# A change to a kernel

A Trainium2 kernel in Tile for eight cores. Each change is traced through the code before it is run; then its result is given, and at the end why.

## The inputs

From the reference program:

~~~python
D_MODEL = 1024
BATCH = 1
SEQ = 512
DEPTH = 1
GLA_HEADS = 4
GLA_DK = D_MODEL // 8
GLA_DV = D_MODEL // 4
GLA_GATE_RANK = 16
GLA_TAU = 16.0
GLA_CHUNK = 64
GLA_K_WIDTH = GLA_HEADS * GLA_DK
GLA_V_WIDTH = GLA_HEADS * GLA_DV
ATT_GROUPS = ((128, 1), (512, 4), (2048, 16))
ATT_HEADS_PER_GROUP = 8
ATT_HEAD_DIM = 64
ATT_BLOCK = 128
ROT_DIM = ATT_HEAD_DIM // 4
ROPE_THETA = 500000.0
ATT_QKV_WIDTH = len(ATT_GROUPS) * ATT_HEADS_PER_GROUP * ATT_HEAD_DIM
ATT_OUT_WIDTH = ATT_HEADS_PER_GROUP * ATT_HEAD_DIM
IN_SPLIT_SIZES = (GLA_K_WIDTH, GLA_K_WIDTH, GLA_V_WIDTH, GLA_V_WIDTH, GLA_GATE_RANK,
                  ATT_QKV_WIDTH, ATT_QKV_WIDTH, ATT_QKV_WIDTH, D_MODEL, D_MODEL)
IN_WIDTH = sum(IN_SPLIT_SIZES)
N_EXPERTS = 32
TOP_K = 4
EXPERT_FF = D_MODEL
SWIGLU_LIMIT = 7.0
SWIGLU_ALPHA = 1.702
MOE_BLOCK = 128
EPS = 1e-5
kernel_name = 'hybrid_gla_dilated_attn_moe'
_drawn_inputs = setup_float32
def setup_float32(seed: int = 0) -> dict:
    key = jax.random.key(0)
    ks = jax.random.split(key, 17)
    def nrm(k, shape, scale):
        return jax.random.normal(k, shape, jnp.float32) * scale
    return {
        'x': nrm(ks[0], (BATCH, SEQ, D_MODEL), 1.0),
        'norm_mix_g': 1.0 + nrm(ks[1], (DEPTH, D_MODEL), 0.02),
        'w_in': nrm(ks[2], (DEPTH, D_MODEL, IN_WIDTH), D_MODEL ** -0.5),
        'gla_gate_up': nrm(ks[3], (DEPTH, GLA_GATE_RANK, GLA_K_WIDTH), GLA_GATE_RANK ** -0.5),
        'gla_gate_bias': nrm(ks[4], (DEPTH, GLA_K_WIDTH), 0.1),
        'gla_norm_g': 1.0 + nrm(ks[5], (DEPTH, GLA_DV), 0.02),
        'w_branch_gla': nrm(ks[6], (DEPTH, GLA_V_WIDTH, D_MODEL), GLA_V_WIDTH ** -0.5),
        'w_branch_att': nrm(ks[7], (DEPTH, ATT_OUT_WIDTH, D_MODEL), ATT_OUT_WIDTH ** -0.5),
        'w_mix_out': nrm(ks[8], (DEPTH, D_MODEL, D_MODEL), D_MODEL ** -0.5),
        'norm_ffn_g': 1.0 + nrm(ks[9], (DEPTH, D_MODEL), 0.02),
        'router_w': nrm(ks[10], (DEPTH, D_MODEL, N_EXPERTS), D_MODEL ** -0.5),
        'router_b': nrm(ks[11], (DEPTH, N_EXPERTS), 0.01),
        'expert_w_gate_up': nrm(ks[12], (DEPTH, N_EXPERTS, D_MODEL, 2 * EXPERT_FF), D_MODEL ** -0.5),
        'expert_b_gate_up': nrm(ks[13], (DEPTH, N_EXPERTS, 2 * EXPERT_FF), 0.01),
        'expert_w_down': nrm(ks[14], (DEPTH, N_EXPERTS, EXPERT_FF, D_MODEL), EXPERT_FF ** -0.5),
        'expert_b_down': nrm(ks[15], (DEPTH, N_EXPERTS, D_MODEL), 0.01),
        'norm_final_g': 1.0 + nrm(ks[16], (D_MODEL,), 0.02),
    }
def setup_float32(seed=0):
    import zlib
    import numpy as np
    out = dict(_drawn_inputs(seed))
    spreads = {}
    factors = {'expert_b_gate_up': 8.0, 'expert_b_down': 8.0, 'norm_final_g': 2.859}
    for name, (base, spread) in spreads.items():
        noise = np.random.default_rng([zlib.crc32(name.encode()), seed]).standard_normal(out[name].shape)
        drawn = base * np.exp(spread * noise) if base else spread * noise
        out[name] = jnp.asarray(drawn.astype(out[name].dtype))
    for name, factor in factors.items():
        out[name] = (out[name] * factor).astype(out[name].dtype)
    return out
def setup_inputs():
    return {k: jnp.asarray(v).astype(jnp.bfloat16) for k, v in setup_float32(0).items()}
~~~

## The kernel

This version passes the check below.

~~~python
import numpy as np
import ml_dtypes
from concourse import mybir
import concourse.bass as bass
BF = mybir.dt.bfloat16
F32 = mybir.dt.float32
FH = mybir.dt.float16
A = mybir.AluOpType
AF = mybir.ActivationFunctionType
RG = [list(range(8))]
EPS = 1e-5
CAP = 96
ALLC = ("core_a", "core_b", "hbm")
def input_shard_spec():
    return {
        "gla_gate_up": (None, None, ("core_a", "core_b")),
        "gla_gate_bias": (None, ("core_a", "core_b")),
        "gla_norm_g": (None, "hbm"),
        "w_branch_gla": (None, None, ALLC),
        "w_branch_att": (None, None, ALLC),
        "w_mix_out": (None, ALLC, None),
        "expert_w_gate_up": (None, ALLC, None, None),
        "expert_b_gate_up": (None, ALLC, None),
        "expert_w_down": (None, ALLC, None, None),
    }
def _tables():
    bf = ml_dtypes.bfloat16
    ident = np.eye(128, dtype=np.float32)
    ii = np.arange(128)
    NEG = -1e30
    q, k = ii[:, None], ii[None, :]
    g0 = np.concatenate([np.where(k >= q, 0.0, NEG), np.where(k <= q, 0.0, NEG)], 1)
    def dil(d):
        off = np.where((q - k) % d == 0, 0.0, NEG)
        dg = np.where(((q - k) % d == 0) & (k <= q), 0.0, NEG)
        return np.concatenate([off, off, off, dg], 1)
    masks = np.concatenate([g0, dil(4), dil(16)], 1)
    j, i = ii[:, None], ii[None, :]
    glam = ((j // 64 == i // 64) & (j <= i)).astype(np.float32)
    ustrict = (j < i).astype(np.float32)
    rot = np.zeros((128, 128), np.float32)
    for h in range(2):
        for m in range(8):
            rot[h * 64 + m + 8, h * 64 + m] = 1
            rot[h * 64 + m, h * 64 + m + 8] = 1
    cb = np.concatenate([rot, glam, ustrict, masks], 1).astype(bf)
    ident = ident.astype(bf)
    inv = 500000.0 ** (-np.arange(8, dtype=np.float32) * (2.0 / 16))
    ang = (np.arange(512, dtype=np.float32)[:, None] * inv[None, :]).astype(np.float32)
    c, s = np.cos(ang).T, np.sin(ang).T
    C = np.ones((64, 512), np.float32)
    S = np.zeros((64, 512), np.float32)
    C[0:8] = c
    C[8:16] = c
    S[0:8] = -s
    S[8:16] = s
    ct = np.tile(C, (2, 1)).astype(np.float16)
    st = np.tile(S, (2, 1)).astype(np.float32)
    return ident, cb, ct, st
def kernel(tc, ins, outs):
    nc = tc.nc
    out = outs[0]
    id_np, cb_np, ct_np, st_np = _tables()
    id_d = nc.inline_tensor(id_np, name="id_tab")
    cb_d = nc.inline_tensor(cb_np, name="cb_tab")
    ct_d = nc.inline_tensor(ct_np, name="ct_tab")
    st_d = nc.inline_tensor(st_np, name="st_tab")
    pid = nc.sync.partition_id()
    hid = pid // 2
    oth = nc.s_assert_within(pid + 1 - 2 * (pid - 2 * hid), 0, 7)
    w_in = ins["w_in"]
    def dma(o, i):
        return nc.sync.dma_start(out=o, in_=i)
    def tt(o, a, b, op, eng=None):
        return (eng or nc.vector).tensor_tensor(out=o, in0=a, in1=b, op=op)
    def ts(o, i, s1, op0, s2=None, op1=None, eng=None):
        kw = {} if op1 is None else dict(op1=op1)
        return (eng or nc.vector).tensor_scalar(out=o, in0=i, scalar1=s1, scalar2=s2, op0=op0, **kw)
    def stt(o, a, s, b, op0, op1, **kw):
        return nc.vector.scalar_tensor_tensor(out=o, in0=a, scalar=s, in1=b, op0=op0, op1=op1, **kw)
    def act(o, i, f, **kw):
        return nc.scalar.activation(out=o, in_=i, func=f, **kw)
    def mm(o, l, r, st, sp, **kw):
        return nc.tensor.matmul(o, lhsT=l, rhs=r, start=st, stop=sp, **kw)
    def exch(out_, in_, **kw):
        with tc.collective(replica_groups=RG, shared_outs=[out_], sems=1) as cc:
            (s,) = cc.sems
            inc = cc.remote_dma_broadcast_einops(out_, in_, remote_sem=s, **kw)
            cc.wait_inc(s, inc, acquire=[out_])
    import contextlib
    es = contextlib.ExitStack()
    with es:
        cst = es.enter_context(tc.sbuf_pool(name="cst", bufs=1))
        wp = es.enter_context(tc.sbuf_pool(name="wp", bufs=3))
        pe_cm = tc.sbuf_pool(name="pe", bufs=1)
        pe = pe_cm.__enter__()
        psa = es.enter_context(tc.psum_pool(name="psa", bufs=4))
        pool = [psa]
        def ps(shape=(128, 512), dt=F32):
            return pool[0].tile(list(shape), dt, tag="ps", name="ps")
        def bank(tag, bufs, esz):
            n = 2048 if tag == "t2" else {"b8": 8192, "b4": 4096, "t1": 1024}[tag]
            def f(shape, dt, name):
                return cst.tile(shape, dt, tag=tag, bufs=bufs, name=name)
            return f
        b8 = bank("b8", 2, 0)
        b4 = bank("b4", 4, 0)
        t2 = bank("t2", 5, 0)
        t1 = bank("t1", 3, 0)
        ones = cst.tile([128, 128], BF, name="ones")
        nc.vector.memset(ones[:], 1.0)
        xT = pe.tile([128, 8, 512], FH, name="xT")
        rmask = pe.tile([128, 512], BF, name="rmask")
        nc.vector.memset(rmask[:], 1.0)
        nc.vector.memset(rmask[:].rearrange("p (c i) -> p c i", i=64)[:, :, 0:1], 0.0)
        def warm(rhs, n):
            p = ps()
            for i in range(n):
                mm(p[:, 0:rhs.shape[-1]], ones[:], rhs, True, True)
        ident = cst.tile([128, 128], BF, name="ident")
        dma(ident[:], id_d[:])
        x_sb = pe.tile([128, 4, 1024], BF, name="x_sb", offset=0)
        for b in range(4):
            dma(x_sb[:, b, :], ins["x"][0, b * 128:(b + 1) * 128, :])
        vr = pe.tile([26, 128], BF, name="vr")
        dma(vr[0:8, :], ins["norm_mix_g"][0].rearrange("(k p) -> k p", p=128))
        dma(vr[8:16, :], ins["norm_ffn_g"][0].rearrange("(k p) -> k p", p=128))
        dma(vr[16:24, :], ins["norm_final_g"].rearrange("(k p) -> k p", p=128))
        dma(vr[24:25, :], ins["gla_gate_bias"][0:1, :])
        dma(vr[25:26, :], ins["gla_norm_g"][0:1, :])
        c128 = pid * 128
        c64 = pid * 64
        def wload(dst, off, n):
            dma(dst, w_in[0, :, bass.ds(off, n)].rearrange("(k p) n -> p k n", p=128))
        R1 = 16384
        wV = pe.tile([128, 8, 464], BF, name="wV", offset=R1)
        wA = [pe.tile([128, 8, 128], BF, name="wA%d" % i, offset=R1 + 7424 + 2048 * i) for i in range(8)]
        R2 = R1 + 7424 + 16384
        wload(wA[0][:, :, 0:64], c64 + 3088, 64)
        wload(wA[0][:, :, 64:128], c64 + 3600, 64)
        wload(wV[:, :, 448:464], 3072, 16)
        wload(wV[:, :, 192:320], c128 + 1024, 128)
        wload(wV[:, :, 320:448], oth * 128 + 1024, 128)
        for g in range(3):
            wload(wV[:, :, g * 64:(g + 1) * 64], c64 + (6160 + g * 512), 64)
        wload(wA[1][:, :, 0:64], c64 + 4624, 64)
        wload(wA[1][:, :, 64:128], c64 + 5136, 64)
        cb = cst.tile([128, 128], BF, name="ustr")
        rg = pe.tile([128, 256], BF, name="rg")
        dma(rg[:], cb_d[:, 0:256])
        rot, glam = rg[:, 0:128], rg[:, 128:256]
        ct = pe.tile([128, 512], FH, name="ct")
        dma(ct[:], ct_d[:])
        st = pe.tile([128, 512], F32, name="st")
        dma(st[:], st_d[:])
        wload(wA[2][:, :, 0:64], c64 + 4112, 64)
        wload(wA[2][:, :, 64:128], c64 + 5648, 64)
        gup = pe.tile([16, 128], BF, name="gup")
        dma(gup[:], ins["gla_gate_up"][0])
        wload(wA[3][:], hid * 128, 128)
        wload(wA[4][:], hid * 128 + 512, 128)
        masks = pe.tile([128, 1280], BF, name="masks")
        dma(masks[:], cb_d[:, 384:384 + 1280])
        mslice = lambda g, n: masks[:, {0: 256, 1: 768, 2: 1280}[g] - n:{0: 256, 1: 768, 2: 1280}[g]]
        wload(wA[5][:], c128 + 2048, 128)
        wload(wA[6][:], c128 + 7696, 128)
        wload(wA[7][:], c128 + 8720, 128)
        xo = pe.tile([64, 1024], BF, name="xo")
        dma(xo[:], ins["x"][0, bass.ds(c64, 64), :])
        wbg = t2([128, 8, 128], BF, "wbg")
        dma(wbg[:], ins["w_branch_gla"][0].rearrange("(s p) n -> p s n", p=128))
        wba = t2([64, 8, 128], BF, "wba")
        dma(wba[:], ins["w_branch_att"][0].rearrange("(s p) n -> p s n", p=64))
        wmix = t2([128, 1024], BF, "wmix")
        dma(wmix[:], ins["w_mix_out"][0])
        ustr = cb
        dma(ustr[:], cb_d[:, 256:384])
        rw_b = cst.tile([128, 8, 32], BF, name="rw_b")
        dma(rw_b[:], ins["router_w"][0].rearrange("(k p) n -> p k n", p=128))
        rb_b = cst.tile([64, 32], BF, name="rb_b")
        dma(rb_b[:], ins["router_b"][0:1, :].broadcast_to([64, 32]))
        bdn = cst.tile([32, 1024], BF, name="bdn")
        dma(bdn[:], ins["expert_b_down"][0])
        br = pe.tile([32, 256], BF, name="br")
        dma(br[:], ins["expert_b_gate_up"][0].rearrange("e (t n) -> (e t) n", n=256))
        def wsrc(e, i):
            return ins["expert_w_gate_up"][0, e, :, i * 1024:(i + 1) * 1024] if i < 2 else ins["expert_w_down"][0, e]
        def wtile(pool_, e, i, gate=None):
            t = pool_.tile([128, 8, 1024], BF, tag="w", name="w")
            src = wsrc(e, i)
            for q in range(4):
                if gate is not None:
                    nc.gpsimd.tensor_copy(t[0:1, 2 * q, 0:1], gate)
                dma(t[:, 2 * q:2 * q + 2], src[q * 256:(q + 1) * 256].rearrange("(k p) n -> p k n", p=128))
            return t
        wt = {}
        order = [(e, i) for e in range(4) for i in range(3)]
        for e, i in order[:3]:
            wt[e, i] = wtile(wp, e, i)
        identh = cst.tile([128, 128], FH, name="identh")
        mh1 = cst.tile([128, 1], F32, name="mh1")
        nc.vector.memset(mh1[:], -0.5)
        epst = cst.tile([128, 1], F32, name="epst")
        nc.vector.memset(epst[:], EPS)
        nc.scalar.preload_act_table_set("natural_log_exp_and_others")
        ssq = cst.tile([128, 4], F32, name="ssq")
        rss, xss, pts = [], [None] * 4, [None] * 4
        def x_sq(b):
            junk = pe.tile([128, 1024], BF, name="junk%d" % b, offset=12288 + 2048 * (b % 2))
            if b == 0:
                stt(junk[:], x_sb[:, b, :], 1.0, x_sb[:, b, :], A.mult, A.mult, accum_out=ssq[:, b:b + 1])
            else:
                act(junk[:], x_sb[:, b, :], AF.Square, accum_out=ssq[:, b:b + 1])
        def x_ts(b):
            rs = cst.tile([128, 1], F32, name="rs", bufs=4)
            ts(rs[:], ssq[:, b:b + 1], 1.0 / 1024, A.mult, EPS, A.add)
            nc.gpsimd.tensor_tensor(out=rs[:], in0=rs[:], in1=mh1[:], op=A.pow)
            rss.append(rs)
        def x_xs(b):
            xs = pe.tile([128, 1024], FH, name="xs%d" % b, offset=8192 + 2048 * (b % 2))
            ts(xs[:], x_sb[:, b, :], rss[b][:, 0:1], A.mult)
            p = ps(shape=(128, 1024), dt=FH)
            for k in range(8):
                nc.tensor.transpose(p[:, k * 128:(k + 1) * 128], xs[:, k * 128:(k + 1) * 128], identh[:])
            pts[b] = p
        def x_ev(b):
            pv = pts[b][:].rearrange("p (k j) -> p k j", k=8)
            tt(xT[:, 0:5, b * 128:(b + 1) * 128], pv[:, 0:5, :], gmix[:, 0:5].unsqueeze(2).broadcast_to([128, 5, 128]), A.mult)
            for k in range(5, 8):
                act(xT[:, k, b * 128:(b + 1) * 128], pv[:, k, :], AF.Copy, scale=gmix[:, k:k + 1])
        ET = mybir.EngineType
        with tc.manual_schedule(engines={ET.PE, ET.DVE, ET.Activation}):
            warm(rmask[:], 14)
            nc.vector.tensor_copy(identh[:], ident[:])
            for b in range(4):
                x_sq(b)
            p = ps(dt=BF)
            nc.tensor.transpose(p[:, 0:26], vr[:], ident[0:26, 0:26])
            vec = cst.tile([128, 26], F32, name="vec")
            gmix, gffn, gfin, gbias, gng = vec[:, 0:8], vec[:, 8:16], vec[:, 16:24], vec[:, 24:25], vec[:, 25:26]
            x_ts(0)
            x_ts(1)
            x_xs(0)
            nc.vector.tensor_copy(vec[:], p[:, 0:26])
            warm(rmask[:], 2)
            x_xs(1)
            x_ts(2)
            x_ev(0)
            warm(rmask[:], 2)
            x_xs(2)
            x_ts(3)
            x_ev(1)
            warm(rmask[:], 3)
            x_xs(3)
            x_ev(2)
            warm(rmask[:], 4)
            x_ev(3)
        def proj(t):
            p = ps()
            for k in range(8):
                mm(p[:], wA[t][:, k, :], xT[:, k, :], k == 0, k == 7)
            return p
        roped = [None] * 3
        lows = [None] * 3
        def rope_tile(t):
            p = proj(t)
            raw = pe.tile([128, 512], FH, name="raw", bufs=2)
            nc.scalar.copy(raw[:], p[:])
            p2 = ps()
            mm(p2[:], rot, raw[:], True, True)
            o = pe.tile([128, 512], FH, name="ro%d" % t)
            ta = pe.tile([128, 512], FH, name="ta")
            tt(o[:], raw[:], ct[:], A.mult, eng=nc.gpsimd)
            tt(ta[:], p2[:], st[:], A.mult)
            tt(o[:], o[:], ta[:], A.add)
            lo = pe.tile([64, 512], FH, name="lo%d" % t)
            nc.scalar.copy(lo[:], o[64:128, :])
            roped[t], lows[t] = o, lo
        rope_tile(0)
        avt = pe.tile([128, 4, 192], FH, name="avt")
        gvt = pe.tile([128, 4, 256], FH, name="gvt")
        glt = pe.tile([128, 4, 16], FH, name="glt")
        for b in range(4):
            p = ps()
            for k in range(8):
                mm(p[:, 0:464], xT[:, k, b * 128:(b + 1) * 128], wV[:, k, :], k == 0, k == 7)
            nc.vector.tensor_copy(glt[:, b, :], p[:, 448:464])
            nc.scalar.copy(avt[:, b, :], p[:, 0:192])
            nc.scalar.copy(gvt[:, b, :], p[:, 192:448])
        p = ps(dt=FH)
        for b in range(4):
            nc.tensor.transpose(p[0:16, b * 128:(b + 1) * 128], glt[:, b, :], identh[:])
        glrT = pe.tile([16, 512], FH, name="glrT", offset=12288)
        nc.vector.tensor_copy(glrT[:], p[0:16, :])
        zp = ps()
        mm(zp[:], gup[:], glrT[:], True, True)
        s32 = lambda name, i: pe.tile([128, 512], F32, name=name, offset=2048 * i)
        za, zm, bcs, e1, e2 = s32("za", 0), s32("zm", 1), s32("bcs", 2), s32("e1", 3), s32("e2", 4)
        act(za[:], zp[:], AF.Abs, bias=gbias)
        act(za[:], za[:], AF.Exp, scale=-1.0)
        act(za[:], za[:], AF.Ln, bias=1.0)
        ts(zm[:], zp[:], gbias, A.add, 0.0, A.min)
        tt(zm[:], zm[:], za[:], A.subtract)
        nc.vector.tensor_tensor_scan(out=bcs[:], data0=rmask[:], data1=zm[:], initial=0.0, op0=A.mult, op1=A.add)
        lnb = cst.tile([128, 1], F32, name="lnb")
        nc.vector.memset(lnb[:], float(np.log(128.0 ** -0.5)))
        dec = pe.tile([128, 8], F32, name="dec")
        act(e2[:], bcs[:], AF.Exp, scale=-1.0 / 16)
        act(dec[:], bcs[:].rearrange("p (c i) -> p c i", i=64)[:, :, 63], AF.Exp, scale=1.0 / 16)
        act(e1[:], bcs[:], AF.Exp, scale=1.0 / 16, bias=lnb[:, 0:1])
        rope_tile(1)
        rope_tile(2)
        qT = [roped[0][0:64, :], lows[0][:], roped[2][0:64, :]]
        kT = [roped[1][0:64, :], lows[1][:], lows[2][:]]
        qe = pe.tile([128, 512], BF, name="qe")
        ke = pe.tile([128, 512], BF, name="ke")
        kd = pe.tile([128, 512], BF, name="kd")
        ysa = pe.tile([64, 512], FH, name="ysa")
        oh = []
        def gla_k():
            p = proj(4)
            tt(ke[:], p[:], e2[:], A.mult)
            tt(kd[:].rearrange("p (c i) -> p c i", i=64), ke[:].rearrange("p (c i) -> p c i", i=64),
               dec[:].unsqueeze(2).broadcast_to([128, 8, 64]), A.mult)
            p = proj(3)
            tt(qe[:], p[:], e1[:], A.mult)
        def gla_state():
            p = ps(dt=BF)
            for b in range(4):
                nc.tensor.transpose(p[:, b * 128:(b + 1) * 128], kd[:, b * 128:(b + 1) * 128], ident[:])
            kdt = pe.tile([128, 4, 128], BF, name="kdt")
            nc.scalar.copy(kdt[:].rearrange("p b n -> p (b n)"), p[:])
            atp = ps()
            for b in range(4):
                s = slice(b * 128, (b + 1) * 128)
                mm(atp[:, s], ke[:, s], qe[:, s], True, True)
            at = pe.tile([128, 512], BF, name="at")
            tt(at[:].rearrange("p (b i) -> p b i", b=4), atp[:].rearrange("p (b i) -> p b i", b=4),
               glam.unsqueeze(1).broadcast_to([128, 4, 128]), A.mult)
            sprev = None
            up = [None, None]
            stb = pe.tile([128, 7, 256], BF, name="stb", offset=12288)
            for n in range(7):
                h0 = (n % 2) * 64
                if n % 4 < 2:
                    up[n % 2] = ps()
                pn = up[n % 2][:, (n % 4) // 2 * 256:(n % 4) // 2 * 256 + 256]
                mm(pn, kdt[h0:h0 + 64, n // 2, :], gvt[h0:h0 + 64, n // 2, :], True, True)
                stf = pe.tile([128, 256], F32, name="stf", bufs=2)
                if n == 0:
                    nc.vector.tensor_copy(stf[:], pn)
                else:
                    stt(stf[:], sprev[:], dec[:, n:n + 1], pn, A.mult, A.add)
                sprev = stf
                nc.gpsimd.tensor_copy(stb[:, n, :], stf[:])
            for half in range(2):
                p = ps()
                vs = slice(half * 128, half * 128 + 128)
                for b in range(4):
                    mm(p[:, b * 128:(b + 1) * 128], gvt[:, b, vs], at[:, b * 128:(b + 1) * 128], True, False, skip_group_check=True)
                    for n in (2 * b, 2 * b + 1):
                        if n > 0:
                            mm(p[:, n * 64:(n + 1) * 64], stb[:, n - 1, vs], qe[:, n * 64:(n + 1) * 64], False, n == 2 * b + 1, skip_group_check=True)
                oh.append(p)
        def sigm(o, z, tmp):
            ts(tmp, z, -80.0, A.max)
            act(tmp, tmp, AF.Exp, scale=-1.0)
            act(tmp, tmp, AF.Ln, bias=1.0)
            act(o, tmp, AF.Exp, scale=-1.0)
        s32b = lambda name: pe.tile([128, 512], F32, name=name, offset={"gz": 0, "gs": 2048, "rsd": 4096, "gt": 10240}[name])
        gs, gz = s32b("gs"), s32b("gz")
        def gla_gr():
            p = proj(5)
            ts(gz[:], p[:], gng, A.mult)
            sigm(gs[:], p[:], gs[:])
            tt(gz[:], gz[:], gs[:], A.mult)
        def gla_out():
            ssp = ps()
            for half in (1, 0):
                sq = pe.tile([128, 512], BF, name="sq%d" % half, offset=R1 + 5120 + 1024 * half)
                act(sq[:], oh[half][:], AF.Square)
                mm(ssp[:], ones[:], sq[:], half == 1, half == 0)
            rsd = s32b("rsd")
            act(rsd[:], ssp[:], AF.Ln, scale=1.0 / 256, bias=epst[:, 0:1])
            act(rsd[:], rsd[:], AF.Exp, scale=-0.5)
            tt(gz[:], gz[:], oh[0][:], A.mult)
            ysg = pe.tile([128, 512], FH, name="ysg")
            tt(ysg[:], gz[:], rsd[:], A.mult)
            yg_all = b8([128, 8, 512], FH, "yg_all")
            exch(yg_all[:], ysg[:], repeat="R p f -> S p R f")
            return yg_all
        def att(qb):
            nks = [min(qb + 1, 2), qb + 1, qb + 1]
            nblk = sum(nks)
            tot = nblk * 128
            parts = [[0, 1], [2]] if nblk > 8 else [[0, 1, 2]]
            mx = pe.tile([128, 8], F32, name="mx", bufs=2)
            pr = pe.tile([128, 1280], FH, name="pr%d" % qb, offset=R1 + 2560 * (qb % 2))
            done = []
            base = 0
            for pi, gs_ in enumerate(parts):
                sc = pool[0].tile([128, 1024], F32, tag="sc", bufs=2, name="sc")
                segs = []
                off = 0
                for g in gs_:
                    n = nks[g] * 128
                    a = off
                    while a < off + n:
                        e_ = min((a // 512 + 1) * 512, off + n)
                        segs.append((g, a, e_, a - off, n))
                        a = e_
                    off += n
                for g, a, e_, o, n in segs:
                    mm(sc[:, a:e_], ident[:], mslice(g, n)[:, o:o + e_ - a], a % 512 == 0, False, skip_group_check=True)
                for g, a, e_, o, n in segs:
                    k0 = (qb + 1) * 128 - n + o
                    mm(sc[:, a:e_], qT[g][:, qb * 128:(qb + 1) * 128], kT[g][:, k0:k0 + e_ - a], False, True, skip_group_check=True)
                nc.vector.tensor_reduce(out=mx[:, 4 * pi:4 * pi + 1], in_=sc[:, 0:off], axis=mybir.AxisListType.X, op=A.max)
                done.append((sc, off, base))
                base += off
            if len(parts) > 1:
                tt(mx[:, 0:1], mx[:, 0:1], mx[:, 4:5], A.max)
            ts(mx[:, 1:2], mx[:, 0:1], -0.125, A.mult)
            for pi, (sc, n, o) in enumerate(done):
                act(pr[:, o:o + n], sc[:, 0:n], AF.Exp, scale=0.125, bias=mx[:, 1:2], accum_out=mx[:, 2 + 3 * pi:3 + 3 * pi])
            if len(parts) > 1:
                tt(mx[:, 2:3], mx[:, 2:3], mx[:, 5:6], A.add)
            nc.vector.reciprocal(mx[:, 3:4], mx[:, 2:3])
            ts(pr[:, 0:tot], pr[:, 0:tot], mx[:, 3:4], A.mult)
            prT = pe.tile([128, 10, 128], FH, name="prT%d" % qb, offset=R1 + 7424 + 2560 * (qb % 2))
            for s0 in range(0, nblk, 5):
                m = min(5, nblk - s0)
                p = ps(shape=(128, 1024), dt=FH)
                for i in range(m):
                    nc.tensor.transpose(p[:, i * 128:(i + 1) * 128], pr[:, (s0 + i) * 128:(s0 + i + 1) * 128], identh[:])
                cp = nc.vector.tensor_copy if s0 else nc.scalar.copy
                cp(prT[:, s0:s0 + m, :].rearrange("p a b -> p (a b)"), p[:, 0:m * 128])
            blk = 0
            otp = ps()
            for g in range(3):
                for kb in range(qb + 1 - nks[g], qb + 1):
                    mm(otp[0:64, 0:128], avt[:, kb, g * 64:(g + 1) * 64], prT[:, blk, :], blk == 0, blk == nblk - 1)
                    blk += 1
            nc.scalar.copy(ysa[:, qb * 128:(qb + 1) * 128], otp[0:64, 0:128])
        sgs = []
        def gates():
            for t in (6, 7):
                p = proj(t)
                z = cst.tile([128, 512], FH, name="sg%d" % t)
                zt = s32b("gt")
                sigm(z[:], p[:], zt[:])
                sgs.append(z)
        gla_k()
        gla_gr()
        gla_state()
        att(3)
        yg_all = gla_out()
        att(2)
        gates()
        att(1)
        att(0)
        ya_all = b8([64, 8, 512], FH, "ya_all")
        exch(ya_all[:], ysa[:], repeat="R p f -> S p R f")
        p = ps(dt=BF)
        for k in range(8):
            nc.tensor.transpose(p[:, k * 64:(k + 1) * 64], xo[:, k * 128:(k + 1) * 128], ident[0:64, 0:64])
        xoT = t1([128, 512], BF, "xoT")
        nc.scalar.copy(xoT[:], p[:])
        p = ps(dt=BF)
        for two in range(2):
            nc.tensor.transpose(p[:, two * 32:two * 32 + 32], br[:, bass.ds(two, 128, step=2)], ident[0:32, 0:32])
        bgu = cst.tile([128, 2, 4, 8], F32, name="bgu")
        nc.vector.tensor_copy(bgu[:].rearrange("p a b c -> p (a b c)"), p[:, 0:64])
        rw = cst.tile([128, 8, 32], F32, name="rw")
        tt(rw[:], rw_b[:], gffn.unsqueeze(2).broadcast_to([128, 8, 32]), A.mult, eng=nc.gpsimd)
        rbf = cst.tile([64, 32], F32, name="rbf")
        nc.gpsimd.tensor_copy(rbf[:], rb_b[:])
        pe_cm.__exit__(None, None, None)
        wp2 = es.enter_context(tc.sbuf_pool(name="wp2", bufs=5, reuse_waits="tile"))
        pg = ps()
        for s in range(8):
            mm(pg[:], wbg[:, s, :], yg_all[:, s, :], s == 0, s == 7)
        mg = t2([128, 512], F32, "mg")
        tt(mg[:], pg[:], sgs[0][:], A.mult)
        pat = ps()
        for s in range(8):
            mm(pat[:], wba[:, s, :], ya_all[:, s, :], s == 0, s == 7)
        mgb = t1([128, 512], BF, "mgb")
        mga = cst.tile([128, 512], F32, name="mga")
        tt(mga[:], pat[:], sgs[1][:], A.mult)
        tt(mgb[:], mg[:], mga[:], A.add)
        rcv2 = []
        for hf in range(2):
            snd2 = b4([128, 8, 4, 64], BF, "snd2")
            for d in range(4):
                dt = hf * 4 + d
                p = ps()
                mm(p[:], wmix[:, dt * 128:(dt + 1) * 128], mgb[:], True, True)
                src = p[:].rearrange("p (r j) -> p r j", r=8)
                if dt % 2:
                    nc.vector.tensor_copy(snd2[:, :, d, :], src)
                else:
                    nc.scalar.copy(snd2[:, :, d, :], src)
            r_ = b4([128, 8, 256], BF, "rcv2")
            exch(r_[:], snd2[:].rearrange("p r d j -> p r (d j)"), rearrange="R p S f -> S p R f")
            rcv2.append(r_)
        warm(snd2[:].rearrange("p r d j -> p (r d j)")[:, 0:512], 4)
        wt[order[3]] = wtile(wp2, *order[3], gate=rcv2[1][0:1, 0, 0:1])
        hT = cst.tile([128, 512], F32, name="hT")
        hnTb = t1([128, 512], FH, "hnTb")
        sp_ = ps()
        lp = ps()
        for hf in range(2):
            s_ = slice(hf * 256, hf * 256 + 256)
            hp = ps()
            mm(hp[:, 0:256], ident[:], xoT[:, s_], True, False)
            for s in range(8):
                mm(hp[:, 0:256], ident[:], rcv2[hf][:, s, :], False, s == 7)
            nc.vector.tensor_copy(hT[:, s_], hp[:, 0:256])
            sq2 = cst.tile([128, 256], BF, name="sq2", bufs=2)
            act(sq2[:], hT[:, s_], AF.Square)
            nc.vector.tensor_copy(hnTb[:, s_], hT[:, s_])
            for k in range(4):
                mm(sp_[0:64, 0:1], sq2[:, k * 64:(k + 1) * 64], ones[:, 0:1], hf == 0 and k == 0, hf == 1 and k == 3)
            for k in range(4):
                kk = hf * 4 + k
                mm(lp[0:64, 0:32], hT[:, kk * 64:(kk + 1) * 64], rw[:, kk, :], kk == 0, kk == 7)
        def rstd_of(sp, nm_):
            r = cst.tile([64, 1], F32, name=nm_)
            ts(r[:], sp[0:64, 0:1], 1.0 / 1024, A.mult, EPS, A.add)
            nc.gpsimd.tensor_tensor(out=r[:], in0=r[:], in1=mh1[0:64, :], op=A.pow)
            return r
        r2 = rstd_of(sp_, "r2")
        p = ps(shape=(128, 1024), dt=FH)
        for k in range(8):
            nc.tensor.transpose(p[0:64, k * 128:(k + 1) * 128], hnTb[:, k * 64:(k + 1) * 64], identh[:])
        hnk = t2([64, 1024], FH, "hnk")
        act(hnk[:], p[0:64, :], AF.Copy, scale=r2[:, 0:1])
        lg = cst.tile([64, 32], F32, name="lg")
        stt(lg[:], lp[0:64, 0:32], r2[:, 0:1], rbf[:], A.mult, A.add)
        mx8 = cst.tile([64, 8], F32, name="mx8")
        nc.vector.max(out=mx8[:], in_=lg[:])
        nm = cst.tile([64, 1], F32, name="nm")
        ts(nm[:], mx8[:, 0:1], -1.0, A.mult)
        gex = cst.tile([64, 32], F32, name="gex")
        act(gex[:], lg[:], AF.Exp, bias=nm[:, 0:1])
        gsum = cst.tile([64, 2], F32, name="gsum")
        nc.vector.memset(mx8[:, 4:8], 3.0e38)
        lg2 = cst.tile([64, 32], F32, name="lg2")
        nc.vector.match_replace(out=lg2[:], in_to_replace=mx8[:], in_values=lg[:], imm_value=-3.0e38)
        msk = cst.tile([64, 32], F32, name="msk")
        tt(msk[:], lg2[:], lg[:], A.not_equal)
        stt(gex[:], gex[:], 1.0, msk[:], A.mult, A.mult, accum_out=gsum[:, 0:1])
        nc.vector.reciprocal(gsum[:, 1:2], gsum[:, 0:1])
        gd = cst.tile([64, 32], F32, name="gd")
        ts(gd[:], gex[:], gsum[:, 1:2], A.mult)
        ga = cst.tile([128, 4, 4], F32, name="ga")
        exch(ga[:], gd[:], rearrange="R (j p) (S e) -> S (R p) j e", sizes=dict(j=4, p=16))
        warm(hnTb[:], 16)
        hn_all = cst.tile([128, 4, 1024], FH, name="hn_all")
        exch(hn_all[:], hnk[:], repeat="R (j p) f -> S (R p) j f", sizes=dict(j=4, p=16))
        for n_ in range(4, 8):
            wt[order[n_]] = wtile(wp2, *order[n_], gate=hn_all[0:1, 0, 0:1])
        gdb = cst.tile([64, 32], BF, name="gdb")
        nc.vector.tensor_copy(gdb[:], gd[:])
        p = ps(dt=BF)
        nc.tensor.transpose(p[0:32, 0:64], gdb[:], ident[0:64, 0:64])
        gdT = cst.tile([32, 64], BF, name="gdT")
        nc.vector.tensor_copy(gdT[:], p[0:32, 0:64])
        for n_ in range(8, 12):
            wt[order[n_]] = wtile(wp if n_ < 11 else wp2, *order[n_])
        mk = cst.tile([128, 16], BF, name="mk")
        gav = ga[:].rearrange("p j e -> p (j e)")
        ts(mk[:], gav, 0.0, A.is_gt)
        pp = ps()
        mm(pp[:, 0:16], ustr[:], mk[:], True, False, skip_group_check=True)
        for sh in (1, 2, 3):
            mm(pp[:, 4 * sh:16], ones[:], mk[:, 0:16 - 4 * sh], False, sh == 3, skip_group_check=True)
        pos = cst.tile([128, 16], F32, name="pos")
        ts(pos[:], mk[:], -10000.0, A.mult, 10000.0, A.add)
        tt(pos[:], pos[:], pp[:, 0:16], A.add)
        iot = cst.tile([128, CAP], FH, name="iot")
        nc.gpsimd.iota(iot[:], pattern=[[1, CAP]], base=0, channel_multiplier=0, allow_small_or_imprecise_dtypes=True)
        P = cst.tile([128, 4, 4, CAP], FH, name="P")
        for e in range(4):
            for j in range(4):
                ts(P[:, j, e, :], iot[:], pos[:, j * 4 + e:j * 4 + e + 1], A.is_equal)
        xg = b8([128, 8, 4, CAP], FH, "xg")
        for eh in range(2):
            for k in range(8):
                p = ps()
                for j in range(4):
                    mm(p[:, 0:2 * CAP], hn_all[:, j, k * 128:(k + 1) * 128], P[:, j, 2 * eh:2 * eh + 2, :].rearrange("p e s -> p (e s)"), j == 0, j == 3)
                o = xg[:, k, 2 * eh:2 * eh + 2, :].rearrange("p e s -> p (e s)")
                if k % 2:
                    ts(o, p[:, 0:2 * CAP], gffn[:, k:k + 1], A.mult)
                else:
                    act(o, p[:, 0:2 * CAP], AF.Copy, scale=gffn[:, k:k + 1])
        PT = [t2([CAP, 2, 512], FH, "PT") for _ in range(2)]
        ysb = b8([CAP, 4, 1024], BF, "ysb")
        def pgt(e):
            pgm = cst.tile([128, 4, CAP], FH, name="pgm", bufs=2)
            for j in range(4):
                c = j * 4 + e
                ts(pgm[:, j, :], iot[:], pos[:, c:c + 1], A.is_equal, gav[:, c:c + 1], A.mult)
            p = ps(dt=FH)
            for j in range(4):
                nc.tensor.transpose(p[0:CAP, j * 128:(j + 1) * 128], pgm[:, j, :], identh[:])
            nc.scalar.copy(PT[e // 2][:, e % 2, :], p[0:CAP, :])
        def gate_up(e):
            aT = []
            for q in range(2):
                pq = pool[0].tile([128, 1024], F32, tag="sc", bufs=2, name="pq")
                for two in (0, 1):
                    for f in range(4):
                        ft = q * 4 + f
                        for k in range(8):
                            mm(pq[:, two * 512 + f * CAP:two * 512 + (f + 1) * CAP], wt[e, q][:, k, bass.ds(f * 256 + two, 128, step=2)], xg[:, k, e, :], k == 0, k == 7)
                pgu = [pq[:, 0:512], pq[:, 512:1024]]
                m_ = lambda name, bufs: cst.tile([128, 4, CAP], FH if name != "ub" else BF, name=name, tag=name, bufs=bufs)
                pv = lambda p: p[:, 0:4 * CAP].rearrange("p (f s) -> p f s", f=4)
                bb = lambda two: bgu[:, two, e, q * 4:q * 4 + 4].unsqueeze(2).broadcast_to([128, 4, CAP])
                gb = cst.tile([128, 4, CAP], F32, name="gb", bufs=1)
                tt(gb[:], pv(pgu[0]), bb(0), A.add)
                ts(gb[:], gb[:], 7.0, A.min)
                gl = m_("gl", 2)
                act(gl[:], gb[:], AF.Sigmoid, scale=1.702)
                ub = cst.tile([128, 4, CAP], F32, name="ub", bufs=1)
                tt(ub[:], pv(pgu[1]), bb(1), A.add)
                ts(ub[:], ub[:], 7.0, A.min, -7.0, A.max)
                a_ = m_("aT", 4)
                stt(ub[:], ub[:], 1.0, gb[:], A.add, A.mult)
                tt(a_[:], ub[:], gl[:], A.mult)
                aT.append(a_)
            return aT
        def down(e, aT):
            for hh in range(2):
                p = ps()
                for f in range(8):
                    mm(p[0:CAP, :], aT[f // 4][:, f % 4, :], wt[e, 2][:, f, hh * 512:(hh + 1) * 512], f == 0, f == 7)
                cp = nc.scalar.copy if hh else nc.vector.tensor_copy
                cp(ysb[:, e, hh * 512:(hh + 1) * 512], p[0:CAP, :])
        prev = None
        for e in range(4):
            cur = gate_up(e)
            pgt(e)
            if prev is not None:
                down(e - 1, prev)
            prev = cur
        down(3, prev)
        rcv4 = []
        for hf in range(2):
            snd4 = b4([128, 8, 4, 64], BF, "snd4")
            for d in range(4):
                k = hf * 4 + d
                p = ps()
                for e in range(4):
                    mm(p[:], ysb[:, e, k * 128:(k + 1) * 128], PT[e // 2][:, e % 2, :], e == 0, e == 3)
                src = p[:].rearrange("p (j r q) -> p j r q", j=4, r=8)
                dst = snd4[:, :, d, :].rearrange("p r (j q) -> p j r q", j=4)
                if k % 2:
                    nc.vector.tensor_copy(dst, src)
                else:
                    nc.scalar.copy(dst, src)
            r_ = b4([128, 8, 256], BF, "rcv4")
            exch(r_[:], snd4[:].rearrange("p r d j -> p r (d j)"), rearrange="R p S f -> S p R f")
            rcv4.append(r_)
        h2b = t1([128, 512], BF, "h2b")
        sp4 = ps()
        for hf in range(2):
            s_ = slice(hf * 256, hf * 256 + 256)
            fp = ps()
            for k in range(4):
                kk = hf * 4 + k
                mm(fp[:, k * 64:(k + 1) * 64], bdn[:, kk * 128:(kk + 1) * 128], gdT[:], k == 0, False, skip_group_check=True)
            for s in range(8):
                mm(fp[:, 0:256], ident[:], rcv4[hf][:, s, :], False, s == 7, skip_group_check=True)
            h2 = cst.tile([128, 256], F32, name="h2", bufs=1)
            tt(h2[:], fp[:, 0:256], hT[:, s_], A.add)
            sq4 = cst.tile([128, 256], BF, name="sq2", bufs=2)
            act(sq4[:], h2[:], AF.Square)
            v3 = lambda ap: ap.rearrange("p (k j) -> p k j", k=4)
            tt(v3(h2b[:, s_]), v3(h2[:]), gfin[:, hf * 4:hf * 4 + 4].unsqueeze(2).broadcast_to([128, 4, 64]), A.mult)
            for k in range(4):
                mm(sp4[0:64, 0:1], sq4[:, k * 64:(k + 1) * 64], ones[:, 0:1], hf == 0 and k == 0, hf == 1 and k == 3)
        r4 = rstd_of(sp4, "r4")
        p = ps(shape=(128, 1024), dt=BF)
        for k in range(8):
            nc.tensor.transpose(p[0:64, k * 128:(k + 1) * 128], h2b[:, k * 64:(k + 1) * 64], ident[:])
        ob = t2([64, 1024], BF, "ob")
        for hf in range(2):
            s_ = slice(hf * 512, hf * 512 + 512)
            if hf:
                ts(ob[:, s_], p[0:64, s_], r4[:, 0:1], A.mult)
            else:
                act(ob[:, s_], p[0:64, s_], AF.Copy, scale=r4[:, 0:1])
            oall = b4([128, 4, 512], BF, "oall")
            exch(oall[:], ob[:, s_], repeat="R (j p) f -> S (R p) j f", sizes=dict(j=4, p=16))
            for j in range(4):
                eng = nc.sync if j % 2 else nc.scalar
                eng.dma_start(out=out[0].rearrange("(r j p) f -> j r p f", r=8, j=4)[j, :, :, s_], in_=oall[:, j, :])
~~~

## The check

Each version is built for the chip and then run in the instruction-level simulator with its race detector on. The run must end, and the outputs must be finite and agree with the reference within bounds. A version can fail by a data race, a semaphore race, a deadlock, NaN or inf, wrong values, a read of memory that it has not written, or a refusal by the build. The simulator fills memory that was never written with NaN and refuses most reads of bytes that still belong to an earlier tile. Tile gives a tile its slot at its first write; tiles of one tag take their slots in the order in which the code first writes them, while other ready work may be reordered; a deadlock over slots is found when the kernel is built.

## Change 1, to the kernel above

~~~diff
--- before.py
+++ after.py
@@ -454,8 +454,8 @@
         gla_gr()
         gla_state()
         att(3)
+        att(2)
         yg_all = gla_out()
-        att(2)
         gates()
         att(1)
         att(0)
@@ -575,17 +575,21 @@
         pp = ps()
         mm(pp[:, 0:16], ustr[:], mk[:], True, False, skip_group_check=True)
         for sh in (1, 2, 3):
-            mm(pp[:, 4 * sh:16], ones[:], mk[:, 0:16 - 4 * sh], False, sh == 3, skip_group_check=True)
+            mm(pp[:, 4 * sh:16], ones[:], mk[:, 0:16 - 4 * sh], False, False, skip_group_check=True)
         pos = cst.tile([128, 16], F32, name="pos")
         ts(pos[:], mk[:], -10000.0, A.mult, 10000.0, A.add)
         tt(pos[:], pos[:], pp[:, 0:16], A.add)
+        for j in range(4):
+            mm(pp[:, 16:20], ones[:], mk[:, 4 * j:4 * j + 4], False, j == 3, skip_group_check=True)
+        cnt = cst.tile([1, 4], mybir.dt.int32, name="cnt")
+        ts(cnt[:], pp[0:1, 16:20], 1.0, A.max, float(CAP), A.min)
         iot = cst.tile([128, CAP], FH, name="iot")
         nc.gpsimd.iota(iot[:], pattern=[[1, CAP]], base=0, channel_multiplier=0, allow_small_or_imprecise_dtypes=True)
         P = cst.tile([128, 4, 4, CAP], FH, name="P")
         for e in range(4):
             for j in range(4):
                 ts(P[:, j, e, :], iot[:], pos[:, j * 4 + e:j * 4 + e + 1], A.is_equal)
-        xg = b8([128, 8, 4, CAP], FH, "xg")
+        xg = b8([128, 8, 4, CAP], BF, "xg")
         for eh in range(2):
             for k in range(8):
                 p = ps()
@@ -596,6 +600,9 @@
                     ts(o, p[:, 0:2 * CAP], gffn[:, k:k + 1], A.mult)
                 else:
                     act(o, p[:, 0:2 * CAP], AF.Copy, scale=gffn[:, k:k + 1])
+        srs = [nc.tensor.shape_register(e) for e in range(4)]
+        regs = [nc.tensor.value_load(cnt[0:1, e:e + 1], min_val=1, max_val=CAP) for e in range(4)]
+        nc.tensor.move_shape(srs, [((1, regs[e]), (1, 1), (1, 1), (1, 1)) for e in range(4)])
         PT = [t2([CAP, 2, 512], FH, "PT") for _ in range(2)]
         ysb = b8([CAP, 4, 1024], BF, "ysb")
         def pgt(e):
@@ -615,7 +622,7 @@
                     for f in range(4):
                         ft = q * 4 + f
                         for k in range(8):
-                            mm(pq[:, two * 512 + f * CAP:two * 512 + (f + 1) * CAP], wt[e, q][:, k, bass.ds(f * 256 + two, 128, step=2)], xg[:, k, e, :], k == 0, k == 7)
+                            mm(pq[:, two * 512 + f * CAP:two * 512 + (f + 1) * CAP].shape_from_register(srs[e]), wt[e, q][:, k, bass.ds(f * 256 + two, 128, step=2)], xg[:, k, e, :].shape_from_register(srs[e]), k == 0, k == 7)
                 pgu = [pq[:, 0:512], pq[:, 512:1024]]
                 m_ = lambda name, bufs: cst.tile([128, 4, CAP], FH if name != "ub" else BF, name=name, tag=name, bufs=bufs)
                 pv = lambda p: p[:, 0:4 * CAP].rearrange("p (f s) -> p f s", f=4)
@@ -629,8 +636,8 @@
                 tt(ub[:], pv(pgu[1]), bb(1), A.add)
                 ts(ub[:], ub[:], 7.0, A.min, -7.0, A.max)
                 a_ = m_("aT", 4)
-                stt(ub[:], ub[:], 1.0, gb[:], A.add, A.mult)
-                tt(a_[:], ub[:], gl[:], A.mult)
+                tt(gb[:], gb[:], gl[:], A.mult)
+                stt(a_[:], ub[:], 1.0, gb[:], A.add, A.mult)
                 aT.append(a_)
             return aT
         def down(e, aT):
~~~

### Trace

1. The diff, in order.
- Hunk 1: `att(2)` moves ahead of `gla_out()`. It touches tags `ps` and `sc`, and the `pe` offsets of `pr2`, `prT2` and `sq*`.
- Hunk 2: the last `pp` matmul loses its stop. Four matmuls write `pp[:, 16:20]`. A new SBUF tile `cnt` [1,4] int32 is written from `pp[0:1, 16:20]`. `xg` goes from FH to BF.
- Hunk 3: four tensor-engine shape registers, four `value_load`s of `cnt`, and one `move_shape`.
- Hunk 4: the gate/up matmuls take output and moving shapes from `srs[e]`. They touch `pq`, tag `sc`, two banks per slot.
- Hunk 5: the SwiGLU product is reordered; it writes `gb` and `a_`.

2. Hunk 1, bytes. Does `att(2)` now overwrite something that `gla_out` needs?
- `pr2` lies at R1+0..2559 and `pr3` at R1+2560..5119.
- `sq0` and `sq1` lie at R1+5120..7167, so they touch neither.
- `prT2` lies at R1+7424..9983, over `wA[0]` and the start of `wA[1]`. Those were read in `rope_tile(0)` and `rope_tile(1)`, long before.
- `rsd`, `gz` and `gs` lie below offset 6144, under R1 = 16384.

There is no overlap in bytes.

3. Hunk 1, slots. `oh[0]` and `oh[1]` each hold one of the four `ps` slots until `gla_out`. `att(3)` and `att(2)` each need two transpose tiles and one `otp`. Each of these is drained by a copy that waits on nothing in `gla_out`: `cp(prT[...], p[...])` and `nc.scalar.copy(ysa[...], otp...)`. Two free slots can therefore serve six tiles in turn. If slots went strictly round instead, an `oh` slot would be wanted. It is released by `act(sq[:], oh[half][:], AF.Square)` and `tt(gz[:], gz[:], oh[0][:], A.mult)`, neither of which reads `ssp` or an attention result. No cycle is visible on either reading.

4. Hunk 2, the counts. The matmul `mm(pp[:, 0:16], ustr[:], mk[:], True, ...)` has start set, so it clears the written-bits of the whole 2 KiB bank, as the Trainium skill's PSUM page states.
- The `sh` matmuls write columns 4..15 only, so the bits of columns 16..19 stay clear.
- j=0 then overwrites columns 16..19 with the column sums of `mk[:, 0:4]`.
- j=1, 2 and 3 add `mk[:, 4:8]`, `mk[:, 8:12]` and `mk[:, 12:16]`.

`mk` is laid out as j*4+e, so column 16+e ends as the number of the 512 tokens routed to local expert e. The missing stop does no harm on hardware: the skill says `last_mm` has no observable effect there.

5. Could the read of `pp[:, 0:16]` into `pos` collide with the added matmuls in the same bank? They belong to one Tile tile, and same-bank accesses from two engines within a tensor are serialized. The `ts` into `cnt` reads PSUM on the vector engine and writes an int32 SBUF tile, which is a legal pair of memories. Its value is clamped to 1..96.

6. Hunk 2, `xg` as BF. 8·4·96·2 = 6144 bytes, as before and under the b8 slot. The gate/up stationary operand is BF, and the moving one is now BF too. Rounding to bf16 before a 1024-term dot product is a small relative error. The routing has already been decided from `hT`, so no expert choice changes.

7. Hunk 3. `cnt` is written by `ts(cnt[:], ...)` before each `value_load(cnt[0:1, e:e + 1], ...)`. The shape `((1, regs[e]), (1, 1), (1, 1), (1, 1))` gives `regs[e]` unit-step elements. The encoding behind `shape_register` is not printed, and the Trainium skill does not say how the tensor engine takes it. The evident meaning is that the free count of the operand becomes `regs[e]`.

8. Hunk 4, the columns written. For expert e with count c, `pq[:, two * 512 + f * CAP:...].shape_from_register(srs[e])` writes c columns instead of 96. For two=0:
- f=0 writes 0..c-1.
- f=1 writes 96..96+c-1.
- f=3 writes 288..288+c-1.

For two=1 the same pattern starts at 512. How large is c? With 512 tokens, four choices each and 32 experts, the mean is 64. CAP = 96 leaves headroom, and nothing forces any expert to reach 96. For c = 64, columns 64..95, 160..191 and so on receive no write from any of the eight k trips.

9. Who reads those columns? `pv = lambda p: p[:, 0:4 * CAP].rearrange(...)` still spans all 384 columns, with no register shape. `tt(gb[:], pv(pgu[0]), bb(0), A.add)` reads 0..383, and `tt(ub[:], pv(pgu[1]), bb(1), A.add)` reads 512..895. Does any line fill the tails first? There is no memset of `pq`, and nothing else writes it. A matmul with start set clears bits, not data, and writes only its own output columns. The tails are therefore read unwritten by this tile.

10. What do the tails hold? Tag `sc` has two slots, and the attention tiles were first written in this order:
- `att(3)` part 0, 768 columns, slot 0.
- `att(3)` part 1, 512 columns, slot 1.
- `att(2)`, 1024 columns, slot 0.
- `att(1)`, 768 columns, slot 1.
- `att(0)`, 384 columns, slot 0.

In rotation, the first `pq` takes slot 1. There the tails below column 768 still hold attention scores of an earlier tile, and columns 768..895 were never written by any `sc` tile. For c = 64, f=2 of two=1 writes 704..767 and leaves 768..799 unwritten, so NaN lies there. If the slots fell the other way, slot 0 would hold old scores of `att(2)` throughout. Either way the read is of bytes this tile did not write.

11. Would the tails be harmless downstream? `pgm` is zero for slots past the count, so `PT` has zero rows there, and finite garbage in `ysb` would be multiplied by zero. That closes the question of values only for finite garbage. It does not make the read legal, and NaN times zero would still be NaN.

12. Hunk 5. `gb*gl`, then `(ub+1)*gb`, is the same product. `gl` was formed from `gb` before the overwrite, which Tile orders. `a_` is fully written in FH.

13. Weighing. Hunks 1, 2 and 5 trace clean. The tail read in `tt(gb[:], pv(pgu[0]), ...)` of expert 0, q=0 is met first, on every schedule, whenever a count is below 96. NaN from slot 1 would come only after that refused read. The forecast is a refused read of stale or unwritten PSUM. The main uncertainty is the unprinted behaviour of the shape registers.

Verdict before the run: it reads memory that it has not written, or goes out of bounds (chance of passing: 6 in 100).

### Result

The version read memory that it had not written, or went out of bounds.

~~~text
concourse.bass_interp.WorkerFailure: Worker process crashed during simulation: 1 (exit code 1), 2 (exit code 1), 3 (exit code 1), 4 (exit code 1), 5 (exit code 1), 6 (exit code 1), 7 (exit code 1), 8 (exit code 1)
Worker 1 raised RuntimeError: Attempt to read data for psum tensor pq_1242 (id: 90) accessed memory that's potentially conflicting with
- sc_740 (line 402, id: 46)
(The other workers' errors are in this exception's `raised`, and on stderr.)
~~~

## Trying a fix

Step 9 found it: `pq_1242` is a gate/up tile whose columns past `regs[e]` no matmul writes, and `sc_740` is an earlier attention tile still owning those bytes. All 96 columns per `f` need a write; the `k == 0` matmul can supply it, since `xg` is full.

~~~diff
--- before.py
+++ after.py
@@ -623,5 +623,10 @@
                         ft = q * 4 + f
                         for k in range(8):
-                            mm(pq[:, two * 512 + f * CAP:two * 512 + (f + 1) * CAP].shape_from_register(srs[e]), wt[e, q][:, k, bass.ds(f * 256 + two, 128, step=2)], xg[:, k, e, :].shape_from_register(srs[e]), k == 0, k == 7)
+                            po = pq[:, two * 512 + f * CAP:two * 512 + (f + 1) * CAP]
+                            xr = xg[:, k, e, :]
+                            if k > 0:
+                                po = po.shape_from_register(srs[e])
+                                xr = xr.shape_from_register(srs[e])
+                            mm(po, wt[e, q][:, k, bass.ds(f * 256 + two, 128, step=2)], xr, k == 0, k == 7, skip_group_check=True)
                 pgu = [pq[:, 0:512], pq[:, 512:1024]]
                 m_ = lambda name, bufs: cst.tile([128, 4, CAP], FH if name != "ub" else BF, name=name, tag=name, bufs=bufs)
~~~

The eight full-width `k == 0` matmuls cover columns 0..383 and 512..895, exactly what both `tt` reads span. Tail columns of `xg` are zero, so the tails hold zero. The set bits let `k` 1..7 accumulate in the first `regs[e]` columns. The new risk is a group whose stop covers fewer columns than its start; `pp` already runs that way with `skip_group_check=True`. Wrong counts or shape-register behaviour could still surface as wrong values. Chance of passing: 82 in 100.

The patched version passed the check.

The pass confirms that giving every column a write closes the refused read; it was not run on a chip. The patch cures the fault: full-width `k == 0` matmuls against the zero tail columns of `xg` write zeros there. It gives up part of the narrowing, one of eight `k` trips in each `f` block, in return for adding no engine dependence. Whether `skip_group_check=True` was needed was not tested alone.

## Why change 1 failed

The deciding rule, that bytes of an earlier tile may not be read, comes from the check's text and the message. Before the change, every `f` block was written at its full CAP = 96 columns, so columns 0..383 and 512..895 were complete when the `tt` reads through `pv` reached them.

On a chip (not run) stale finite scores would be cancelled by the zero rows of `PT`. Columns that no `sc` tile wrote hold whatever an earlier kernel left, as the Trainium skill's PSUM page states. A NaN there might survive the zero rows, so harm is unclear.

The trace in hindsight. The forecast was right, by the right cause; steps 8 and 9 decided it.

Step 10 has one false phrase: "slot 0 would hold old scores of `att(2)` throughout". In the rotation it lists, `att(0)` comes last in slot 0 and rewrites columns 0..383 (nblk = 3, 3·128 = 384); only 384..1023 stay from `att(2)`.

Step 13 is too wide in "on every schedule, whenever a count is below 96": expert 0 reads a tail only if its own count is below 96, and no printed line fixes which of the ready reads runs first.

Step 7 rested on the unprinted shape register, "The evident meaning is"; the refused read and the pass of the patched version agree with that reading. Neither run shows whether the unwritten columns of slot 1 would have given NaN.

To carry over. When a change narrows a matmul's output by a runtime count, check every full-width reader of that PSUM tile and find which line writes the tail, above all where its tag is shared with earlier tiles.
